# A change to a kernel

A Trainium2 kernel in Tile. Each change is traced through the code before it is run; then its result is given, and at the end why.

## The inputs

From the reference program:

~~~python
D_MODEL = 1024
BATCH = 1
SEQ = 2048
DEPTH = 1
D_MIX = D_MODEL
D_GLA = D_MIX // 2
D_MLA = D_MIX - D_GLA
GLA_HEADS = 4
GLA_DV = D_GLA // GLA_HEADS
GLA_DK = GLA_DV // 2
GLA_QK = GLA_HEADS * GLA_DK
GLA_GATE_RANK = 16
GLA_TAU = 16.0
GLA_CHUNK = 64
MLA_HEADS = 4
MLA_DV = D_MLA // MLA_HEADS
MLA_D_NOPE = 128
MLA_D_ROPE = 64
MLA_Q_RANK = 256
MLA_KV_RANK = 128
ROPE_THETA = 10000.0
Q_BLOCK = 128
RMS_EPS = 1e-6
LN_EPS = 1e-5
DEEPNORM_ALPHA = (2.0 * DEPTH) ** 0.25
DEEPNORM_BETA = (8.0 * DEPTH) ** -0.25
IN_SPLITS = (GLA_QK, GLA_QK, D_GLA, D_GLA, GLA_GATE_RANK, GLA_GATE_RANK,
             MLA_Q_RANK, MLA_KV_RANK, MLA_D_ROPE, D_MLA)
IN_COLS = sum(IN_SPLITS)
kernel_name = "hymba_gla_mla_deepnorm_encoder"
~~~

The reference program's inputs, by name, type and shape:

~~~text
x: float32 [1, 2048, 1024]
positions: int32 [1, 2048]
w_in: float32 [1, 1024, 2528]
gla_wg2_fwd: float32 [1, 16, 256]
gla_bg_fwd: float32 [1, 256]
gla_wg2_bwd: float32 [1, 16, 256]
gla_bg_bwd: float32 [1, 256]
gla_norm_g: float32 [1, 128]
mla_q_norm_g: float32 [1, 256]
mla_w_uq: float32 [1, 256, 768]
mla_kv_norm_g: float32 [1, 128]
mla_w_ukv: float32 [1, 128, 1024]
w_out: float32 [1, 1024, 1024]
ln_g: float32 [1, 1024]
ln_b: float32 [1, 1024]
~~~

## The kernel

This version passes the check below. Parts that the changes do not touch are left out, as marked.

~~~python
import math
from contextlib import ExitStack, contextmanager
import numpy as np
import concourse.bass as bass
import concourse.tile as tile
from concourse import mybir
F32 = mybir.dt.float32
F32R = mybir.dt.float32r
I32 = mybir.dt.int32
AF = mybir.ActivationFunctionType
ALU = mybir.AluOpType
AX = mybir.AxisListType
PSUM = bass.MemoryType.PSUM
DRAM = bass.MemoryType.DRAM
P = 128
S = 2048
D = 1024
NK = D // P
NCH = S // P
# ... lines 20 to 24 left out
A_PLACE = (0, 384, 768)
QB = 512
NQB = S // QB
NKT = S // P
# ... lines 29 to 58 left out
ENGINES = tuple(getattr(mybir.EngineType, n) for n in ("PE", "Activation", "DVE", "Pool", "SP"))
LATE_ORDER = ENGINES[1], ENGINES[3], ENGINES[4]
RND = 1.5 * 2.0 ** 23
SUM_DVE = (0, 1, 2, 5)
SUM_POOL = (3, 4, 6, 7)
PLACE = dict(
    copy=0.73,
    max=1.21,
    sub=(9.47, 8.65, 7.39, 7.37, 7.49, 6.63, 6.95, 7.44),
    exp=(10.18, 9.95, 7.63, 9.15, 8.26, 9.12, 7.84, 8.01),
    hi=(10.39, 10.41, 9.81, 10.32, 9.82, 10.74, 10.53, 10.47),
    lo=(11.99, 11.22, 11.21, 12.62, 11.98, 11.51, 10.87, 10.63),
    pv=(12.35, 12.1, 11.89, 12.65, 12.27, 12.25, 12.14, 11.45),
    acc=(12.45, 11.78, 12.32, 0, 10.57, 11.24, 10.03, 9.22),
    acc0=10.78,
    tmax=1.26,
    rmax=1.27,
    bmax=1.48,
    tot=11.2,
    tsum=12.04,
    rcp=13.55,
    keep=14.21,
    oh=12.34,
    ol=12.99,
    y=16.55,
    yc=16.9,
)
PLACE_LAST = dict(
    max=(1.21,) * 7 + (0.72,),
    copy=(0.73,) * 7 + (1.0,),
    sub=(9.67, 8.74, 8.38, 6.77, 10.45, 3.53, 9.53, 5.55),
    exp=(10.14, 9.35, 10.49, 8.31, 13.01, 14.59, 17.1, 18.05),
    hi=(10.43, 11.83, 12.21, 14.39, 15.18, 22.96, 28.7, 34.03),
    lo=(15.35, 16.07, 20.38, 20.41, 24.45, 25.82, 33.5, 36.25),
    pv=(16.29, 16.53, 21.45, 24.62, 26.22, 30.32, 41.89, 43.83),
    acc=(11.54, 13.81, 13.58, 13.82, 21.36, 25.57, 30.56, 39.92),
)
PRE_W, PRE_BLOCK = 4, 9
PLACE_OUT = dict(
    hi0=(-26.0, -16.05, -6.97, 34.17),
    lo0=(-23.84, -12.96, -6.1, 40.96),
    gate=(-20.72, -12.46, -4.41, 43.92),
    hi1=(-19.28, -11.15, 1.03, 47.74),
    lo1=(-16.82, -9.22, 22.19, 48.77),
    pre_hi=1.22,
    pre_lo=3.57,
    w_hi=0.74,
    w_step=6.49,
    w_lo=4.26,
    part=(1.05, 2.03, 5.45, 8.05, 10.24, 17.37, 21.96, 27.24),
    whole=(24.99, 55.73),
    sum=(38.16, 49.19),
)
# ... lines 112 to 122 stand in the diff
    ipd=(0.056, 0.811),
    Ob=(0.141, 0.861),
    tm=(0.532, 1.152),
    pqr=(0.849, 1.355),
    tq=(1.06, 1.482),
    xh=(-0.19, -0.054),
    sqO=(0.272, 0.988),
    rgl=(0.283, 1.029),
    sqm=(0.14, 0.858),
    rml=(0.352, 0.993),
    cq=(0.519, 1.042),
    ckv=(0.513, 1.1),
    vh=(0.732, 1.218),
    krsh=(0.45, 0.972),
    cqTh=(0.624, 1.184),
    ckvTh=(0.64, 1.277),
    krT=(0.848, 1.233),
    qrTh=(1.16, 1.587),
    oT=(0.392, 1.103),
    oib=(0.24, 0.881),
    ss=(0.278, 1.005),
    rgd=(0.359, 1.067),
    og=(0.391, 1.102),
    ssm=(0.277, 0.958),
    rmd=(0.401, 1.006),
    krf=(0.208, 0.848),
    cqTl=(0.758, 1.284),
    ckvTl=(0.687, 1.321),
    qrf=(0.853, 1.411),
    qrTl=(1.25, 1.687),
    xl=(-0.154, 0.109),
    M=(-0.337, 0.299),
    Sf1=(-0.582, 0.202),
    Sf2=(-0.48, 0.285),
    krfa=(0.262, 0.862),
    krsl=(0.456, 1.044),
    vl=(0.859, 1.227),
    qrfa=(0.95, 1.459),
    lS=(-0.504, 0.261),
    lq=(-0.391, -0.03),
    lo=(-0.5, 0.357),
    lu=(0.098, 0.639),
    lx=(-0.578, -0.186),
    soT=(1.119, 1.45),
    pz=(0.25, 0.306, 0.318, 0.429, 0.527, 0.531, 0.557, 0.559),
    gm1=0.823,
    gm2=0.832,
    gm3=0.837,
    gm4=0.845,
    sgm=1.17,
    pq=1.435,
    qah=1.501,
    qal=1.59,
    sqa=1.629,
    sqr=1.869,
    lset=-1.3,
    u15=-0.21,
    u14=0.25,
    wS=-0.163,
    wH=0.341,
    wL=0.47,
    pb0=-0.328,
    wa0=0.287,
    wh0=0.516,
    wl0=0.654,
    pb1=-0.256,
    wa1=-0.068,
    wh1=0.165,
# ... lines 191 to 196 stand in the diff
    ipd=(-0.491, 0.847),
    Ob=(0.066, 0.896),
    tm=(0.445, 1.143),
    pqr=(0.716, 1.336),
    tq=(1.11, 1.512),
    xh=(-0.3, 1.403),
    sqO=(0.469, 0.999),
    rgl=(0.603, 1.027),
    sqm=(0.073, 0.865),
    rml=(0.101, 0.976),
    cq=(0.33, 1.098),
    ckv=(0.414, 1.115),
    vh=(0.521, 1.151),
    krsh=(0.247, 0.988),
    cqTh=(0.547, 1.205),
    ckvTh=(0.483, 1.183),
    krT=(0.871, 1.252),
    qrTh=(1.276, 1.598),
    oT=(0.805, 1.172),
    oib=(0.459, 0.956),
    ss=(0.596, 1.015),
    rgd=(0.636, 1.064),
    og=(0.804, 1.171),
    ssm=(0.095, 0.913),
    rmd=(0.194, 1.009),
    krf=(-0.407, 0.869),
    cqTl=(0.579, 1.316),
    ckvTl=(0.54, 1.33),
    qrf=(0.968, 1.46),
    qrTl=(1.322, 1.703),
    xl=(1.031, 1.013),
    M=(-0.426, 0.04),
    Sf1=(-1.303, -0.0225),
    Sf2=(-0.613, -0.022),
    krfa=(-0.119, 0.94),
    krsl=(0.252, 1.09),
    vl=(0.627, 1.365),
    qrfa=(1.04, 1.476),
    lS=(-1.12, -1.093),
    lq=(-1.8, 0.09),
    lo=(-0.452, -1.813),
    lu=(0.24, -0.036),
    lx=(-3.463, 0.129),
    soT=(1.342, 1.45),
    pz=(-0.249, -0.195, -0.111, -0.018, 0.405, 0.452, 0.485, 0.622),
    gm1=0.643,
    gm2=0.815,
    gm3=0.82,
    gm4=0.83,
    sgm=1.056,
    pq=1.431,
    qah=1.57,
    qal=1.599,
# ... lines 250 to 252 left out
PLACE_C_LAST = dict(
# ... lines 254 to 258 left out
    tm=(0.495, 1.083),
    pqr=(0.749, 1.284),
# ... lines 261 to 266 left out
    cq=(0.463, 1.041),
    ckv=(0.35, 1.075),
    vh=(0.865, 1.252),
    krsh=(0.33, 0.782),
    cqTh=(0.52, 1.143),
    ckvTh=(0.714, 1.558),
    krT=(0.677, 1.11),
# ... lines 274 to 282 left out
    cqTl=(0.598, 1.211),
    ckvTl=(0.88, 1.703),
    qrf=(0.795, 1.556),
# ... lines 286 to 291 left out
    krsl=(0.395, 0.879),
    vl=(0.968, 2.242),
    qrfa=(0.871, 2.029),
# ... lines 295 to 316 left out
class K:
# ... lines 318 to 321 left out
    def hi(self, dst, src, eng="act"):
        nc = self.nc
        if eng == "act":
            return nc.scalar.activation(dst, src, AF.Copy).ins
        else:
            return nc.vector.tensor_copy(dst, src).ins
    def lo(self, dst, src, hi, eng="dve"):
        e = self.nc.vector if eng == "dve" else self.nc.gpsimd
        return e.tensor_tensor(dst, src, hi.bitcast(F32), ALU.subtract).ins
# ... lines 331 to 348 left out
    def part(self, name):
# ... lines 350 to 353 left out
        for i in traced[n:]:
            self.parts.setdefault((i.engine, name), []).append(i)
# ... lines 356 to 388 left out
    def load_w(self, pool, stage, src, ncols, tag, k, lo_eng="dve", hi_eng="act", bufs=None):
        wh = pool.tile([P, ncols], F32R, tag=f"{tag}h{k}", name=f"{tag}h{k}")
        wl = pool.tile([P, ncols], F32R, tag=f"{tag}l{k}", name=f"{tag}l{k}")
        st = stage.tile([P, ncols], F32, tag=f"st{ncols}", name=f"{tag}s{k}", bufs=bufs)
        self.nc.sync.dma_start(st, src)
        self.hi(wh, st, hi_eng)
        self.lo(wl, st, wh, lo_eng)
        return wh, wl
    def load_ws(self, pool, srcs, ncols, tag, on_pool=(), high_first=False):
        names = lambda p: [f"{tag}{p}{k}" for k in range(NK)]
        raw = [pool.tile([P, ncols], F32, tag=tag, name=n) for n in names("r")]
        for r, src in zip(raw, srcs):
            self.w_load = self.nc.sync.dma_start(r, src).ins
        yield
        wh = [pool.tile([P, ncols], F32R, tag=tag, name=n) for n in names("h")]
        W = []
        if high_first:
            for h, r in zip(wh, raw):
                self.hi(h, r)
        for k, n in enumerate(names("l")):
            wl = pool.tile([P, ncols], F32R, tag=tag, name=n)
            if not high_first:
                self.hi(wh[k], raw[k])
            self.lo(wl, raw[k], wh[k], "pool" if k in on_pool else "dve")
            W.append((wh[k], wl))
        yield W
    def load_x(self, c, name, n=1, parts=1):
        xs = []
        for j in range(n):
            xf = self.xfp.tile([P, NK, P], F32, tag="xf", name=f"{name}f{n * c + j}", bufs=2)
            for k in range(0, NK, NK // parts):
                ks = slice(k, k + NK // parts)
                self.nc.sync.dma_start(xf[:, ks], self.ins["xT"][n * c + j][:, ks])
            xs.append(xf)
        return xs
    def split_x(self, pool, xs, c, name, eng="pool", parts=1):
        n = len(xs)
        xh = pool.tile([P, NK, n, P], F32R, tag="xh", name=f"{name}h{c}", bufs=2)
        xl = pool.tile([P, NK, n, P], F32R, tag="xl", name=f"{name}l{c}", bufs=2)
        for j, xf in enumerate(xs):
            for k in range(0, NK, NK // parts):
                ks = slice(k, k + NK // parts)
                self.hi(xh[:, ks, j], xf[:, ks])
                self.lo(xl[:, ks, j], xf[:, ks], xh[:, ks, j], eng)
        return xh, xl
    def run(self):
        tc, nc, ins = self.tc, self.nc, self.ins
        with ExitStack() as top:
            cp = top.enter_context(tc.tile_pool(name="const", bufs=1))
            self.cp = cp
            dp = top.enter_context(tc.tile_pool(name="scr", bufs=1, space=DRAM))
            self.qd_s = [dp.tile([P, H * P], F32, name=f"qd_s{c}") for c in range(NCH)]
            self.oi_s = [dp.tile([P, H * P], F32, name=f"oi_s{c}") for c in range(NCH)]
            self.su_s = [dp.tile([P, H * P], F32, name=f"su_s{c}") for c in range(NCH)]
            self.u_s = [dp.tile([P, H * P], F32, name=f"u_s{c}") for c in range(NCH)]
# ... lines 444 to 449 stand in the diff
            self.ob_s = [dp.tile([P, H, QB], F32, name=f"ob_s{b}") for b in range(NQB)]
            ident = cp.tile([P, P], F32, name="ident")
            self.ident = ident
            self.gkv_c = cp.tile([P, 1], F32, name="gkv_c")
            self.gn_c = cp.tile([P, 1], F32, name="gn_c")
            self.cw = cp.tile([P, NCH, 3, H], F32, name="cw")
            psum = ExitStack()
            pspool = lambda n: psum.enter_context(tc.tile_pool(name=n, bufs=2, space=PSUM, reuse_waits="tile"))
            self.gp, self.ip, self.tr = pspool("gp"), pspool("ip"), pspool("tr")
            self.xfp = top.enter_context(tc.tile_pool(name="xfp", bufs=2, reuse_waits="tile"))
            edge = top.enter_context(tc.tile_pool(name="edge", bufs=1, side="right"))
            edge.tile([P, 8], F32, name="edge")
            self.keep = top.enter_context(tc.tile_pool(name="keep", bufs=1, side="right", reuse_waits="tile"))
            wgs = ExitStack()
            self.wgp = wgs.enter_context(tc.tile_pool(name="wgp", bufs=2 * NK + 1, side="right", reuse_waits="tile"))
            self.xab = wgs.enter_context(tc.tile_pool(name="xab", bufs=2, side="right"))
            self.wgate = []
            self.wl = None
            self.sweep_a()
            self.wz = top.enter_context(tc.tile_pool(name="wz", bufs=2 * NK + 1, reuse_waits="tile"))
            bcs = ExitStack()
            self.wm = bcs.enter_context(tc.tile_pool(name="wm", bufs=2 * NK + 1, reuse_waits="tile"))
            self.bc = bcs.enter_context(tc.tile_pool(name="bc", bufs=1, reuse_waits="tile"))
            self.wl = bcs.enter_context(tc.tile_pool(name="wl", bufs=2, reuse_waits="tile"))
            self.late_gates()
            wgs.close()
            rp = top.enter_context(tc.tile_pool(name="res", bufs=1, side="right", reuse_waits="tile"))
            self.ckvT_h = rp.tile([P, NKT, P], F32R, name="ckvT_h")
            self.ckvT_l = rp.tile([P, NKT, P], F32R, name="ckvT_l")
            self.kr = rp.tile([P, NKT, P], F32R, name="krs")
            self.vh = rp.tile([P, NKT, P], F32R, name="vh")
            self.vl = rp.tile([P, NKT, P], F32R, name="vl")
            self.sweep_c()
            bcs.close()
            psum.close()
            self.wof = top.enter_context(tc.tile_pool(name="wof", bufs=PRE_W, side="right", reuse_waits="tile"))
            self.attention()
    def rope_angles(self, pos_i, pos_f, invf, hpi):
        V = self.nc.vector
        V.tensor_copy(pos_f, pos_i)
        A, n, r2 = self.sin[:, :, 1, :], self.sin[:, :, 0, :], self.cos
        V.tensor_tensor(A, pos_f[:, :, None].to_broadcast([P, NCH, 32]),
                        invf[:, None, :].to_broadcast([P, NCH, 32]), ALU.mult)
        yield
        def nround(mod):
            V.tensor_scalar(n, A, 1.0 / mod, RND, ALU.mult, ALU.add)
            V.tensor_scalar(n, n, RND, None, ALU.subtract)
        def take(dst, c):
            V.scalar_tensor_tensor(dst, n, -c, dst, ALU.mult, ALU.add)
        twopi = 2.0 * math.pi
        big = twopi * 512.0
        m1, rest = _trunc(big, 11)
        m2, rest = _trunc(rest, 11)
        m3, m4 = _trunc(rest, 11)
        nround(big)
        take(A, m1)
        yield
        take(A, m2)
        V.tensor_scalar(r2, n, -m3, None, ALU.mult)
        take(r2, m4)
        yield
        p1, rest = _trunc(twopi, 15)
        p2, p3 = _trunc(rest, 15)
        nround(twopi)
        yield
        take(A, p1)
        take(A, p2)
        yield
        take(r2, p3)
        V.tensor_tensor(A, A, r2, ALU.add)
        yield
        nround(twopi)
        yield
        take(A, p1)
        take(A, p2)
        take(A, p3)
        yield
        V.tensor_scalar(A, A, 3.1415925, -3.1415925, ALU.min, ALU.max)
        V.memset(hpi, math.pi / 2)
        V.scalar_tensor_tensor(r2, A, -1.0, A, ALU.mult, ALU.max)
        yield
    def rope_tables(self, hpi):
        tc, nc, V = self.tc, self.nc, self.nc.vector
        keep = tc.keep_in_program_order
        keep(nc.scalar.activation(self.sin[:, :, 1, :], self.sin[:, :, 1, :], AF.Sin))
        keep(nc.scalar.activation(self.cos, self.cos, AF.Sin, scale=-1.0, bias=hpi))
        keep(nc.scalar.preload_act_table_set(EXP_LN))
        V.tensor_scalar(self.sin[:, :, 0, :], self.sin[:, :, 1, :], -1.0, None, ALU.mult)
    def sweep_a(self):
        tc, nc, ins, cp = self.tc, self.nc, self.ins, self.cp
        with ExitStack() as ctx:
# ... lines 541 to 558 left out
            with tc.tile_pool(name="sta", bufs=1, reuse_waits="tile") as sta:
# ... lines 560 to 564 left out
                for g, (_, n) in enumerate(A_GROUPS):
                    k = 0
                    for m in W_PIECES[g]:
                        if g == 0 and k in (0, NK // 2):
                            xs = slice(k, k + NK // 2)
# ... lines 570 to 573 left out
                        st = sta.tile([P, m, n], F32, name=f"was{g}_{k}")
                        nc.sync.dma_start(st, ins[f"wA{g}"][:, k:k + m])
                        ks, cs = slice(k, k + m), slice(A_PLACE[g], A_PLACE[g] + n)
                        with self.in_order(worder):
                            for e in [slice(j, j + 1) for j in range(m)] if g == 0 else [slice(0, m)]:
                                kh, kl = wah[:, ks, cs][:, e], wal[:, ks, cs][:, e]
                                ops = self.hi(kh, st[:, e]), self.lo(kl, st[:, e], kh)
                        k += m
                        wdone.append(ops)
                    if g == 1:
                        nc.sync.dma_start(self.ident, ins["ident"])
# ... lines 585 to 606 left out
            def step(i, steps):
                def after(g, k):
                    for n, d, *count in steps.get((g, k), ()):
# ... lines 610 to 629 left out
            step(0, {(1, 5): [("lrT", "cur")]})
# ... lines 631 to 633 left out
            for k, raw in enumerate(self.wgr):
# ... lines 635 to 646 left out
            for i in range(4, NCH):
                c = ch[i]["c"]
                with self.in_order(last):
# ... lines 650 to 655 left out
                    step(i, STEPS_A_FIRST if i == 4 else STEPS_A if c else STEPS_A_LAST)
# ... lines 657 to 670 left out
            self.xlate.append(self.split_x(self.xab, self.xraw, NCH - 2, "xb", "dve", 2))
# ... lines 672 to 676 left out
    def products(self, d, g, after=lambda g, k: None):
# ... lines 678 to 717 left out
    def turn(self, d, n, src):
        t = d["g1"].tile([P, H, 2, 32], F32, tag=f"{n}x", name=f"{n}x_{d['c']}")
        self.nc.vector.transpose(t.rearrange("p h a t -> p (h a t)"), src)
        dst = self.qk_s["qk".index(n)][d["c"]].rearrange("(a r) h (b t) -> b r h a t", a=2, b=4)
        for b in range(4):
            self.nc.sync.dma_start(dst[b], t[32 * b:32 * b + 32])
    def turned(self, d, n):
        t = d[f"{n}T"] = self.t512(d, f"{n}2", bufs=2)
        for r in (slice(0, 64), slice(64, 128)):
# ... lines 727 to 759 left out
    def ga_wg(self, k):
# ... lines 761 to 764 left out
        self.wgate.append((wh, wl))
# ... lines 766 to 790 left out
    def late_gate(self, c, xh, xl, pool):
# ... lines 792 to 796 left out
        self.ulate.append((self.u_s[c], self.sl))
# ... lines 798 to 801 left out
    def ga_lrT(self, d):
        nc, c = self.nc, d["c"]
        tp = d["tr"].tile([P, 512], F32, tag="tr", name=f"lrT{c}")
        nc.tensor.transpose(tp[:98, :P], d["lr"].bitcast(F32), self.ident)
        yield
        d["lrT"] = d["g1"].tile([98, P], F32R, tag="lrT", name=f"lrTs{c}")
        self.hi(d["lrT"], tp[:98, :P])
# ... lines 809 to 856 left out
    def ga_q(self, d):
        nc, c = self.nc, d["c"]
        qT = d.get("qT")
        if qT is None:
            qT = d["tr"].tile([P, H, P], F32, tag="tr", name=f"qT{c}")
            for h in range(H):
                nc.tensor.transpose(qT[:, h], d["q2"][:, h].rearrange("p a d -> p (a d)"), self.ident)
# ... lines 864 to 868 left out
    def ga_k(self, d):
        nc, c = self.nc, d["c"]
        kT = d.get("kT")
        if kT is None:
            kT = d["tr"].tile([P, H, P], F32, tag="tr", name=f"kT{c}")
            for h in range(H):
                nc.tensor.transpose(kT[:, h], d["k2"][:, h].rearrange("p a d -> p (a d)"), self.ident)
# ... lines 876 to 879 left out
    def ga_kt(self, d):
        nc, c = self.nc, d["c"]
        kt = d["tr"].tile([P, H, P], F32, tag="tr", name=f"kt{c}")
        for h in range(H):
            nc.tensor.transpose(kt[:, h], d["kd"][:, h], self.ident)
# ... lines 885 to 888 left out
    def ga_intra(self, d):
        nc, c = self.nc, d["c"]
        Ap = d["gp"].tile([P, 2, H, P], F32, tag="gp", name=f"Ap{c}")
        for h in range(H):
            for j, r in enumerate((slice(0, 64), slice(64, 128))):
# ... lines 894 to 910 left out
    def ga_state(self, d):
        nc, c = self.nc, d["c"]
        Sb, cw = d["Sb"], self.cw[:, c]
        lo, up = slice(0, 64), slice(64, 128)
# ... lines 915 to 929 left out
    def ga_bst(self, d):
        nc, c, Sb, cw = self.nc, d["c"], d["Sb"], self.cw[:, d["c"]]
        up = slice(64, 128)
# ... lines 933 to 940 left out
        self.store(c).dma_start(self.su_s[c][up], f2(Sm))
        yield
        if c > 0:
            nc.gpsimd.tensor_tensor(Sb[up], Sb[up], col(2), ALU.mult)
        yield
    def late_gates(self):
        tc, nc, ins, bc = self.tc, self.nc, self.ins, self.bc
        self.xch = bc.tile([P, NK, 2, P], F32R, name="xch")
        self.xcl = bc.tile([P, NK, 2, P], F32R, name="xcl")
        self.wqr_h = bc.tile([P, 2, 256], F32R, name="wqr_h")
        self.wqr_l = bc.tile([P, 2, 256], F32R, name="wqr_l")
        self.wabs_h = bc.tile([P, 2, H, P], F32R, name="wabs_h")
        self.wabs_l = bc.tile([P, 2, H, P], F32R, name="wabs_l")
        wm = self.load_ws(self.wm, [ins["wB"][k, :, 512:960] for k in range(NK)], 448, "wm", high_first=True)
        wz = self.load_ws(self.wz, [ins["wB"][k, :, 960:1472] for k in range(NK)], 512, "wz", high_first=True)
        next(wm)
        next(wz)
        xc = self.load_x(0, "xc")
        with self.after(self.w_load):
            xc += self.load_x(1, "xc")
        with self.part("wm"):
            self.Wm = next(wm)
        self.late_gate(NCH - 1, *self.xlate[0], self.ip)
        with self.part("c0"):
            self.split_c(xc[0], 0, "dve")
        with self.part("c1"):
            self.split_c(xc[1], 1, "dve")
        self.late_gate(NCH - 2, *self.xlate[1], self.gp)
        with self.part("wz"):
            self.Wz = next(wz)
        self.tail = {e: self.merge(e, names) for e, names in zip(ENGINES[1:], (TAIL_ACT, TAIL_DVE))}
    def split_c(self, xf, j, eng="pool"):
        self.hi(self.xch[:, :, j], xf)
        self.lo(self.xcl[:, :, j], xf, self.xch[:, :, j], eng)
    def sweep_c(self):
        with ExitStack() as ctx:
            self.w1 = ctx.enter_context(self.tc.tile_pool(name="wk2", bufs=1, reuse_waits="tile"))
            self.sm = ctx.enter_context(self.tc.tile_pool(name="smc", bufs=2, reuse_waits="tile"))
            chunks = [dict(c=c, j=c % 2, st=c // 2) for c in range(NCH)]
            steps = [dict(st=st, ch=chunks[2 * st:2 * st + 2]) for st in range(NCH // 2)]
            for d in chunks:
                d["step"] = steps[d["st"]]
            self.Sf = None
            todo = []
            def put(n, st, fn, *a, j=None):
                last = st == len(steps) - 1
                p = PLACE_C[n]
                p = (last and PLACE_C_LAST.get(n)) or (not st and PLACE_C_FIRST.get(n)) or p
                todo.append((st + (p if j is None else p[j]), len(todo), fn, a))
            for n in SETUP_C:
                put(n, 0, getattr(self, "su_" + n))
            for s in steps:
                for n in range(8):
# ... lines 994 to 1005 stand in the diff
                    fn(*a)
    def su_lset(self):
        nc, ins, w1 = self.nc, self.ins, self.w1
        self.gq = self.bc.tile([P, 2], F32, name="gq")
        self.gkv_b = w1.tile([P, H, P], F32, tag="oT", name="gkv_b", bufs=2)[:, 0]
        t1 = w1.tile([P, 2, 512], F32, tag="qa", name="wkr")
        self.wkT = t1[:, 0].rearrange("p (h l) -> p h l", h=H)
        self.wqr = t1[:, 1].rearrange("p (c d) -> p c d", c=2)
        self.wqT = w1.tile([P, H, 256], F32, tag="gm", name="wqT")
        for t, n in ((self.gq, "gq_col"), (self.gkv_b, "gkv_bc"), (self.wqr, "wqr"), (self.wkT, "wkT"),
                     (self.wqT, "wqT"), (self.gkv_c, "gkv_col"), (self.gn_c, "gn_col")):
            nc.sync.dma_start(t, ins[n])
        self.wa = [None, None]
    def su_u15(self):
        self.nc.sync.dma_start(*self.ulate[0])
    def su_u14(self):
        self.nc.sync.dma_start(*self.ulate[1])
    def su_wS(self):
        nc, gq, wqr = self.nc, self.gq, self.wqr
        nc.scalar.activation(gq, gq, AF.Copy, scale=QK_SCALE)
        for ct in range(2):
            nc.scalar.activation(wqr[:, ct], wqr[:, ct], AF.Copy, scale=gq[:, ct:ct + 1])
    def su_wH(self):
        self.hi(self.wqr_h, self.wqr)
    def su_wL(self):
        self.lo(self.wqr_l, self.wqr, self.wqr_h, "pool")
    def absorb_w(self, ct):
        pa = self.pa = self.tr.tile([P, H, P], F32, tag="tr", name=f"pabs{ct}")
        for h in range(H):
            self.nc.tensor.matmul(pa[:, h], self.wqT[:, h, ct * P:(ct + 1) * P], self.wkT[:, h], start=True, stop=True)
        self.wa[ct] = pa
    def scale_w(self, ct):
        wa = self.w1.tile([P, H, P], F32, tag=f"qrT{'hl'[ct]}", name=f"wabs{ct}")
        self.nc.vector.scalar_tensor_tensor(wa, self.wa[ct], self.gq[:, ct:ct + 1],
                                            self.gkv_b[:, None, :].to_broadcast([P, H, P]), ALU.mult, ALU.mult)
        self.wa[ct] = wa
    def high_w(self, ct):
        self.hi(self.wabs_h[:, ct], self.wa[ct])
    def low_w(self, ct):
        self.lo(self.wabs_l[:, ct], self.wa[ct], self.wabs_h[:, ct], "pool")
    su_pb0, su_pb1 = (lambda self, ct=ct: self.absorb_w(ct) for ct in range(2))
    su_wa0, su_wa1 = (lambda self, ct=ct: self.scale_w(ct) for ct in range(2))
    su_wh0, su_wh1 = (lambda self, ct=ct: self.high_w(ct) for ct in range(2))
    su_wl0, su_wl1 = (lambda self, ct=ct: self.low_w(ct) for ct in range(2))
    def c_pz(self, s, n):
        last = s["st"] == NCH // 2 - 1
        if n == 0:
            s["pz"] = self.gp.tile([P, H, 256], F32, tag="gp", name=f"pz{s['st']}")
        order = [(h, k) for h in range(H) for k in range(NK)]
        if last:
            order = [(h, k) for p in range(2) for k in range(NK) for h in (p, p + 2)]
        x2 = lambda t, k: t[:, k].rearrange("p a t -> p (a t)")
        part = [(h, k, p) for h, k in order[4 * n:4 * n + 4] for p in range(3)]
        if n == 0 and s["st"]:
# ... lines 1060 to 1065 left out
    def c_gm1(self, s):
        s["gm"] = self.w1.tile([P, H, 256], F32, tag="gm", name=f"gm{s['st']}")
# ... lines 1068 to 1074 left out
    def of_step(self, s):
        return s["st"] // 2, slice((s["st"] % 2) * 256, (s["st"] % 2) * 256 + 256)
# ... lines 1077 to 1079 left out
    def c_pq(self, s):
        pq = s["pq"] = self.gp.tile([P, H, 256], F32, tag="gp", name=f"pq{s['st']}")
# ... lines 1082 to 1086 left out
    def c_qah(self, s):
        s["qh"] = self.w1.tile([P, H, 256], F32R, tag="qa", name=f"qah{s['st']}")
        self.hi(s["qh"], s["pq"])
    def c_qal(self, s):
        s["ql"] = self.w1.tile([P, H, 256], F32R, tag="gm", name=f"qal{s['st']}")
        self.lo(s["ql"], s["pq"], s["qh"])
    def c_sqa(self, s):
        b, qs = self.of_step(s)
        for t, dst in zip((s["qh"], s["ql"]), self.qa_s[b]):
            self.nc.sync.dma_start(dst[:, :, qs], t.bitcast(F32))
    def c_sqr(self, s):
        b, qs = self.of_step(s)
        for t, dst in zip(s["qrT"], self.qr_s[b]):
            for pr in range(2):
                self.nc.sync.dma_start(dst[2 * pr:2 * pr + 2, :, qs].rearrange("h d t -> (h d) t"),
                                       t[:, pr].rearrange("p a t -> p (a t)").bitcast(F32))
    def c_lx(self, d):
        d["xf"], = self.load_x(d["c"], "xc")
    def c_xh(self, d):
        self.hi(self.xch[:, :, d["j"]], d["xf"])
    def c_xl(self, d):
        self.lo(self.xcl[:, :, d["j"]], d["xf"], self.xch[:, :, d["j"]], "pool")
    def c_ip(self, d, n):
        if n == 0:
            d["pm"] = self.ip.tile([P, 512], F32, tag="ip", name=f"ipm{d['c']}")
        order = [(p, k) for k in range(NK) for p in range(2)] + [(2, k) for k in range(NK)]
        if not d["st"]:
            order = [(p, k) for k in range(NK) for p in range(3)]
        for p, k in order[6 * n:6 * n + 6]:
            x = (self.xch, self.xch, self.xcl)[p]
            self.nc.tensor.matmul(d["pm"][:, :448], x[:, k, d["j"]], self.Wm[k][p % 2],
                                  start=(p, k) == order[0], stop=(p, k) == order[-1])
    def c_sqm(self, d):
        sq = self.w1.tile([P, 256], F32, tag="sqm", name=f"sqm{d['c']}")
        ss = d["ssm"] = self.sm.tile([P, 2], F32, tag="ssm", name=f"ssm{d['c']}")
        Ac = self.nc.scalar
        Ac.activation(sq, d["pm"][:, 0:256], AF.Square, accum_out=ss[:, 0:1])
        Ac.activation(sq[:, 0:P], d["pm"][:, 256:384], AF.Square, accum_out=ss[:, 1:2])
    def c_ssm(self, d):
        for i, n in ((0, 256), (1, 128)):
            ss = d["ssm"][:, i:i + 1]
            self.nc.vector.tensor_scalar(ss, ss, 1.0 / n, RMS_EPS, ALU.mult, ALU.add)
    def c_rml(self, d):
        d["rm"] = self.rsqrt_a(self.sm, d["ssm"], 2, f"rm{d['c']}", d["pm"][:, 448:])
    def c_rmd(self, d):
        d["rm"] = self.rsqrt_b(*d["rm"])
    def c_cq(self, d):
        d["cq"] = self.w1.tile([P, 256], F32, tag="cq", name=f"cq{d['c']}")
        self.nc.scalar.activation(d["cq"], d["pm"][:, 0:256], AF.Copy, scale=d["rm"][:, 0:1])
    def c_ckv(self, d):
        d["ckv"] = self.w1.tile([P, P], F32, tag="ckv", name=f"ckv{d['c']}")
        self.nc.scalar.activation(d["ckv"], d["pm"][:, 256:384], AF.Copy, scale=d["rm"][:, 1:2])
    def c_krf(self, d):
        d["kr"] = self.w1.tile([P, 1, 64], F32, tag="krf", name=f"krf{d['c']}")
        d["krt"] = self.rope(d["kr"], d["pm"][:, 384:448].rearrange("p (h d) -> p h d", h=1), d["c"], 1)
    def c_krfa(self, d):
        self.nc.gpsimd.tensor_tensor(d["kr"], d["kr"], d["krt"], ALU.add)
    def c_krsh(self, d):
        d["krs"] = self.w1.tile([P, 2, 64], F32R, tag="krs", name=f"krs{d['c']}")
        self.hi(d["krs"][:, 0], d["kr"][:, 0])
    def c_krsl(self, d):
        self.lo(d["krs"][:, 1], d["kr"][:, 0], d["krs"][:, 0], "pool")
    def c_vh(self, d):
# ... lines 1150 to 1160 stand in the diff
            for p in "hl":
                s[f"cqT_{p}"] = self.w1.tile([P, 2, 2, P], F32R, tag=f"cqT_{p}", name=f"cqT_{p}{d['st']}")
        self.hi(s["cqT_h"][:, :, d["j"]], d["tm"][:, 0:2])
    def c_cqTl(self, d):
        s, j = d["step"], d["j"]
        self.lo(s["cqT_l"][:, :, j], d["tm"][:, 0:2], s["cqT_h"][:, :, j])
    def c_ckvTh(self, d):
        self.hi(self.ckvT_h[:, d["c"]], d["tm"][:, 2])
    def c_ckvTl(self, d):
        self.lo(self.ckvT_l[:, d["c"]], d["tm"][:, 2], self.ckvT_h[:, d["c"]])
    def c_krT(self, d):
        self.hi(self.kr[:, d["c"]], d["tm"][:, 3])
    def c_pqr(self, d):
        pq = d["pqr"] = self.tr.tile([P, 512], F32, tag="tr", name=f"pqr{d['c']}")
        s, j = d["step"], d["j"]
        for ct in range(2):
            self.mm3(pq[:, :256], s["cqT_h"][:, ct, j], s["cqT_l"][:, ct, j], self.wqr_h[:, ct], self.wqr_l[:, ct],
                     start=(ct == 0), stop=(ct == 1))
    def c_qrf(self, d):
        d["qr"] = self.w1.tile([P, H, 64], F32, tag="qrf", name=f"qrf{d['c']}")
        d["qrt"] = self.rope(d["qr"], d["pqr"][:, :256].rearrange("p (h d) -> p h d", h=H), d["c"], H)
    def c_qrfa(self, d):
        self.nc.gpsimd.tensor_tensor(d["qr"], d["qr"], d["qrt"], ALU.add)
    def c_tq(self, d):
        tq = d["tq"] = self.tr.tile([P, 4, P], F32, tag="tr", name=f"tq{d['c']}")
        for pr in range(2):
            self.nc.tensor.transpose(tq[:, pr], d["qr"][:, 2 * pr:2 * pr + 2].rearrange("p h d -> p (h d)"), self.ident)
    def c_qrTh(self, d):
        s = d["step"]
        if "qrT" not in s:
            s["qrT"] = [self.w1.tile([P, 2, 2, P], F32R, tag=f"qrT{p}", name=f"qrT{p}{d['st']}") for p in "hl"]
        self.hi(s["qrT"][0][:, :, d["j"]], d["tq"][:, 0:2])
    def c_qrTl(self, d):
        qrT, j = d["step"]["qrT"], d["j"]
        self.lo(qrT[1][:, :, j], d["tq"][:, 0:2], qrT[0][:, :, j])
    def gl_load(self, d, tag, src):
        d[tag] = self.wl.tile([P, H, P], F32, tag=tag, name=f"{tag}{d['c']}", bufs=3 if tag == "ub" else 2)
        self.nc.sync.dma_start(d[tag].rearrange("p h t -> p (h t)"), src[d["c"]])
    def c_lS(self, d):
        self.gl_load(d, "SU", self.su_s)
    def c_lq(self, d):
        self.gl_load(d, "qdb", self.qd_s)
    def c_lo(self, d):
        self.gl_load(d, "oib", self.oi_s)
    def c_lu(self, d):
        self.gl_load(d, "ub", self.u_s)
    def c_Sf1(self, d):
        d["Sf"], self.Sf = self.Sf, self.w1.tile([64, H, P], F32, tag="Sf", name=f"Sf{d['c']}", bufs=2)
        cw = self.cw[0:64, d["c"]]
        if d["c"]:
            self.nc.gpsimd.tensor_tensor(self.Sf, d["Sf"], cw[:, 2, :, None].to_broadcast([64, H, P]), ALU.mult)
    def c_Sf2(self, d):
        if d["c"]:
            self.nc.gpsimd.tensor_tensor(self.Sf, self.Sf, d["SU"][0:64], ALU.add)
# ... lines 1215 to 1222 left out
    def c_Ob(self, d):
        t = self.gp.tile([P, 2, H, P], F32, tag="gp", name=f"Ob{d['c']}")
        d["Ob"], d["rp"] = t[:, 0], t[:, 1, 0]
# ... lines 1226 to 1229 left out
    def c_sqO(self, d):
        d["og"] = self.w1.tile([P, H, P], F32, tag="og", name=f"og{d['c']}", bufs=2)
        self.nc.scalar.activation(d["og"], d["Ob"], AF.Square)
    def c_ss(self, d):
        V = self.nc.vector
        ss = d["ss"] = self.sm.tile([P, H], F32, tag="ss", name=f"ss{d['c']}")
        V.tensor_reduce(d["rp"][:, :H], d["og"], AX.X, ALU.add)
        V.tensor_scalar(ss, d["rp"][:, :H], 1.0 / P, RMS_EPS, ALU.mult, ALU.add)
    def c_rgl(self, d):
        d["rg"] = self.rsqrt_a(self.sm, d["ss"], H, f"rg{d['c']}", d["rp"][:, H:])
# ... lines 1240 to 1245 left out
    def c_oT(self, d):
        f2 = lambda t: t.rearrange("p h t -> p (h t)")
        d["oT"] = self.w1.tile([P, H, P], F32, tag="oT", name=f"oT{d['c']}", bufs=2)
        self.nc.vector.transpose(f2(d["oT"]), f2(d["og"]))
    def c_soT(self, d):
        t = d["oT"].rearrange("p h (a t) -> p h a t", a=4)
        dst = self.oa_s[d["c"]].rearrange("(a r) h (b t) -> b r h a t", a=4, b=4)
        for b in range(4):
            self.nc.sync.dma_start(dst[b], t[32 * b:32 * b + 32])
    def rope(self, dst, src, c, n):
        V = self.nc.vector
        t = self.w1.tile([P, n, 2, 32], F32, tag=f"rope{n}", name=f"rope{n}_{c}")
        s4 = src.rearrange("p h (a d) -> p h a d", a=2)
        cos = self.cos[:, c, None, :].to_broadcast([P, 2 * n, 32])
        V.tensor_tensor(dst.rearrange("p h (a d) -> p (h a) d", a=2),
                        src.rearrange("p h (a d) -> p (h a) d", a=2), cos, ALU.mult)
# ... lines 1262 to 1276 left out
    def attention(self):
# ... lines 1278 to 1280 left out
        NP = NKT // 2
        with ExitStack() as ctx:
# ... lines 1283 to 1291 left out
            def fetch(i):
                h, b = blocks[i]
                q = stt[i]["q"] = []
                for p, src in zip("hl", self.qa_s[b]):
                    q.append(qp.tile([P, QB], F32R, tag="wz", name=f"q{p}{i}"))
                    nc.sync.dma_start(q[-1].bitcast(F32), src[:, h])
                for p, src in zip("hl", self.qr_s[b]):
                    q.append(qp.tile([P, QB], F32R, tag="wz", name=f"r{p}{i}"))
                    for r in (slice(0, 64), slice(64, 128)):
                        nc.sync.dma_start(q[-1][r].bitcast(F32), src[h])
            def scores(i, j):
# ... lines 1303 to 1305 left out
                for e in range(2):
                    kh, kl, kr = (t[:, 2 * j + e] for t in (self.ckvT_h, self.ckvT_l, self.kr))
# ... lines 1308 to 1310 left out
                    mm(ps[:, e], kr, rh, start=False, stop=False)
                    mm(ps[:, e], kr, rl, start=False, stop=True)
# ... lines 1313 to 1316 left out
            def smax(i, j):
# ... lines 1318 to 1320 left out
                src = s if i == 0 else ps
                if j == 0:
                    d["rm"] = self.keep.tile([P, QB], F32, tag="rm", name=f"rm{i}")
                    V.tensor_tensor(d["rm"], src[:, 0], s[:, 1], ALU.max)
                else:
                    for e in range(2):
                        V.tensor_tensor(d["rm"], src[:, e], d["rm"], ALU.max)
            def tmax(i):
                d = stt[i]
                d["x"] = pX.tile([P, 4, P], F32, tag="x", name=f"mx{i}")
                for e in range(4):
                    nc.tensor.transpose(d["x"][:, e], d["rm"][:, e * P:(e + 1) * P], self.ident)
# ... lines 1333 to 1336 left out
            def bmax(i):
                d = stt[i]
                d["mb"] = pM.tile([P, QB], F32, tag="mb", name=f"mb{i}")
                for e in range(4):
                    nc.tensor.transpose(d["mb"][:, e * P:(e + 1) * P], d["mc"][:, e:e + 1].to_broadcast([P, P]),
                                        self.ident)
# ... lines 1343 to 1373 left out
            def pv(i, j):
# ... lines 1375 to 1378 left out
                for e in range(2):
                    kt = 2 * j + e
                    self.mm3(d["o"], self.vh[:, kt], self.vl[:, kt], ph[:, e], pl[:, e],
                             start=(kt == 0), stop=(kt == NKT - 1))
# ... lines 1383 to 1393 left out
            def tsum(i):
                d = stt[i]
                d["x"] = close(i, [P, 4, P], f"sx{i}", (pA, "ap"))
                for e in range(4):
                    nc.tensor.transpose(d["x"][:, e], d["as"][:, 0, e * P:(e + 1) * P], self.ident)
# ... lines 1399 to 1407 left out
            def turn(i):
                d = stt[i]
                t = pA.tile([P, QB], F32, tag="ap", name=f"rt{i}")
                nc.tensor.transpose(t[0:4, 0:P], d["rc"], self.ident)
# ... lines 1412 to 1425 left out
            def y(i):
# ... lines 1427 to 1429 left out
                hs = slice(h * P, (h + 1) * P)
# ... lines 1431 to 1447 left out
            todo = []
            def put(place, fn, *a):
                todo.append((place, len(todo), fn, a))
# ... lines 1451 to 1455 left out
            for i in range(nb):
                for j in range(NP):
                    t = NP * i + j
                    put(t, scores, i, j)
                    for n, f in (("copy", copy), ("max", smax), ("sub", sub), ("exp", exp), ("hi", phi), ("lo", plo),
                                 ("pv", pv), ("acc", acc)):
                        if n != "acc" or j != SUM_POOL[0] or i == nb - 1:
                            put(t + at(n, i, j), f, i, j)
                put(NP * i + at("acc0", i), acc0, i)
                for n, f in (("tmax", tmax), ("rmax", rmax), ("bmax", bmax)) + {nb - 1: (), nb - 2: own_late}.get(i, own):
                    put(NP * i + NP - 1 + at(n, i), f, i)
                if i + 2 < nb:
                    put(NP * i + 4.05, fetch, i + 2)
            out = PLACE_OUT
            end = NP * nb
            for k in range(NK):
# ... lines 1472 to 1477 left out
                if k == 0:
                    put(hi - 6, op.fetch_w, k)
                put(hi, op.split_hi, k)
                put(lo, op.split_lo, k)
                if k + 1 < NK:
                    put(lo + 0.01, op.fetch_w, k + 1)
                else:
                    put(max(lo, end + 26) + 0.02, op.load_ln)
                put(end + out["part"][k], lambda k: [op.part(o, k) for o in first[:2]], k)
            for c, o in enumerate(first):
                put(end + (out["lo1"][c - 1] + 0.01 if c else out["hi0"][0] - 6), op.load, o)
                for j in range(2):
                    put(end + out[f"hi{j}"][c], op.hi, o, j)
                    put(end + out[f"lo{j}"][c], op.lo, o, j)
                put(end + out["gate"][c], op.gate, o)
            for c in range(2):
                put(end + out["sum"][c] - 0.01, op.load_res, first[c])
                for n in range(2):
                    put(end + out["sum"][c], op.residual, first[c], n)
                    for k in range(NK):
                        put(end + out["whole"][c] + 0.3 * (NK * n + k), op.part, first[2 + c], k, (n,))
            last = {}
            for _, _, fn, a in sorted(todo, key=lambda e: e[:2]):
                with self.in_order(last):
                    fn(*a)
            late = dict(last)
            fixed = lambda: self.in_order(late, LATE_ORDER)
            rest = {c: o for c, o in enumerate(first)}
# ... lines 1506 to 1547 left out
class OutProj:
# ... lines 1549 to 1553 left out
    def slot(self, name, dt=F32):
# ... lines 1555 to 1577 left out
    def load(self, o):
        kern, nc, c = self.k, self.nc, o["c"]
        b, cs = c // 4, slice((c % 4) * P, (c % 4 + 1) * P)
        of = o["of"] = kern.xfp.tile([P, 2, 4, P], F32, tag="xf", name=f"of{c}")
# ... lines 1582 to 1587 left out
        nc.sync.dma_start(gr[:, 0], kern.gm_s[b][:, :, cs])
        nc.sync.dma_start(gr[:, 1], kern.r_s[b][:, :, cs].to_broadcast([P, 4, P]))
        nc.sync.dma_start(of[:, 1], kern.ob_s[b][:, :, cs])
        o["oh"], o["ol"] = [], []
    def gate(self, o):
        of, gr = o["of"], o["gr"]
        for n in range(2):
            self.nc.gpsimd.tensor_tensor(of[:, 1], of[:, 1], gr[:, n], ALU.mult)
    def hi(self, o, j):
        o["oh"].append(self.qp.tile([P, 4, P], F32R, tag="wz", name=f"oh{o['c']}_{j}"))
        self.k.hi(o["oh"][j], o["of"][:, j])
    def lo(self, o, j):
        o["ol"].append(self.qp.tile([P, 4, P], F32R, tag="wz", name=f"ol{o['c']}_{j}"))
# ... lines 1601 to 1629 left out
    def last_product(self, o):
        c = o["c"]
        tiles = [self.ps.tile([P, 2, 512], F32, tag="pS", name=f"po{c}")[:, 0]]
# ... lines 1633 to 1636 left out
        for i, cs in enumerate((slice(0, 512), slice(512, 768), slice(768, 1024))):
            ps = tiles[i][:, :cs.stop - cs.start]
            for k in range(NK):
                wh, wl = self.W[k]
                self.k.mm3(ps, o["oh"][k // 4][:, k % 4], o["ol"][k // 4][:, k % 4], wh[:, cs], wl[:, cs],
                           start=(k == 0), stop=(k == NK - 1))
            rr = f2(o["rr"])[:, cs]
            self.nc.vector.scalar_tensor_tensor(rr, f2(o["xr"])[:, cs], ALPHA, ps, ALU.mult, ALU.add)
# ... lines 1645 to 1667 left out
def layouts(inputs):
# ... lines 1669 to 1672 left out
    q, k, v, gate, lrf, lrb, cq, ckv, kr, mg = (slice(cols[i], cols[i + 1]) for i in range(10))
# ... lines 1674 to 1678 left out
    for n, (c0, m) in enumerate(A_GROUPS):
        a[f"wA{n}"] = wA[:, :, c0:c0 + m]
    a["wB"] = cat(gate, cq, ckv, kr, mg).reshape(NK, P, 1472)
# ... lines 1682 to 1706 left out
    a["ident"] = np.eye(P, dtype=np.float32)
# ... lines 1708 to 1729 left out
~~~

## The check

Each version is built for the chip and then run in the instruction-level simulator with its race detector on. The run must end, and the outputs must be finite and agree with the reference within bounds. A version can fail by a data race, a semaphore race, a deadlock, NaN or inf, wrong values, a read of memory that it has not written, or a refusal by the build. The simulator fills memory that was never written with NaN and refuses most reads of bytes that still belong to an earlier tile. Tile gives a tile its slot at its first write; tiles of one tag take their slots in the order in which the code first writes them, while other ready work may be reordered; a deadlock over slots is found when the kernel is built. The race detector takes semaphore waits and drains, with what follows from them, as order. Queue order serves between TensorE's matmuls and transposes, except in the row-tile case below; on another engine it does not order a compute instruction's write after an earlier compute instruction's read, whatever the distance. It also counts as data races, when nothing orders them, two engines on one PSUM bank and 32-partition quadrant, reads included; two matmuls from different row tiles of one tiling mode into one bank and quadrant; and two Pool instructions in which different Q7 cores both read or both write the same 16 partitions, the cores being counted from each operand's start partition. A wait on an engine's compute instruction covers its earlier compute instructions. Most reads of SBUF or PSUM bytes last written under another tensor's name are refused, padding included.

## Change 1, to the kernel above

~~~diff
--- before.py
+++ after.py
@@ -112,11 +112,15 @@
 SETUP_C = ("lset", "u15", "u14", "wS", "wH", "wL", "pb0", "wa0", "wh0", "wl0", "pb1", "wa1", "wh1", "wl1")
 STEP_C = ("gm1", "gm2", "gm3", "gm4", "sgm", "pq", "qah", "qal", "sqa", "sqr")
 CHUNK_C = ("lx", "xh", "xl", "lS", "lq", "lo", "lu", "sqm", "ssm", "rml", "rmd", "cq", "ckv", "krf", "krfa",
-    "krsh", "krsl", "vh", "vl", "tm", "cqTh", "cqTl", "ckvTh", "ckvTl", "krT", "pqr", "qrf", "qrfa",
+    "krsh", "krsl", "vh", "vl", "kvx", "tm", "cqTh", "cqTl", "ckvTh", "ckvTl", "krT", "pqr", "qrf", "qrfa",
     "tq", "qrTh", "qrTl", "Sf1", "Sf2", "M", "Ob", "oib", "sqO",
     "ss", "rgl", "rgd", "og", "oT", "soT")
 FETCH_C = ("lx", "xh", "xl")
+LAST_C = ("ckvTh", "ckvTl", "krT")
+KV_LOADS = ((0, 12, 6.98), (12, 14, 7.99))
 PLACE_C = dict(
+    skv=1.65,
+    kvx=(1.02, 1.44),
     ipa=(-0.08, 0.695),
     ipb=(-0.014, 0.701),
     ipc=(0.026, 0.723),
@@ -191,6 +195,8 @@
     wl1=0.556,
 )
 PLACE_C_FIRST = dict(
+    skv=1.66,
+    kvx=(0.95, 1.5),
     ipa=(-1.874, 0.381),
     ipb=(-1.582, 0.655),
     ipc=(-0.643, 0.818),
@@ -444,6 +450,7 @@
             self.qa_s = [[dp.tile([P, H, QB], F32, name=f"q{p}_s{b}") for p in "hl"] for b in range(NQB)]
             self.qr_s = [[dp.tile([H, 64, QB], F32, name=f"r{p}_s{b}") for p in "hl"] for b in range(NQB)]
             self.gm_s = [dp.tile([P, H, QB], F32, name=f"gm_s{b}") for b in range(NQB)]
+            self.kv_s = dp.tile([P, NCH, 3, P], F32, name="kv_s")
             self.oa_s = [dp.tile([P, H, P], F32, name=f"oa_s{c}") for c in range(NCH)]
             self.qk_s = [[dp.tile([64, H, P], F32, name=f"{n}_s{c}") for c in range(NCH)] for n in ("qx", "kx")]
             self.r_s = [dp.tile([1, H, QB], F32, name=f"r_s{b}") for b in range(NQB)]
@@ -994,12 +1001,19 @@
                     put("pz", s["st"], self.c_pz, s, n, j=n)
                 for n in STEP_C:
                     put(n, s["st"], getattr(self, "c_" + n), s)
+                if s["st"] < len(steps) - 1:
+                    put("skv", s["st"], self.c_skv, s)
             for d in chunks:
                 for n in range(4):
                     put("ip" + "abcd"[n], d["st"], self.c_ip, d, n, j=d["j"])
                 for n in CHUNK_C:
+                    late = d["st"] == len(steps) - 1
+                    if n in (LAST_C if not late else ("kvx",)):
+                        continue
                     if (d["st"] or n not in FETCH_C) and (d["c"] < NCH - 1 or n not in ("Sf1", "Sf2")):
                         put(n, d["st"], getattr(self, "c_" + n), d, j=d["j"])
+            for a, b, place in KV_LOADS:
+                todo.append((place, len(todo), self.kv_load, (slice(a, b),)))
             last = dict(self.tail)
             for _, _, fn, a in sorted(todo, key=lambda e: e[:2]):
                 with self.in_order(last):
@@ -1150,11 +1164,28 @@
         self.hi(self.vh[:, d["c"]], d["ckv"])
     def c_vl(self, d):
         self.lo(self.vl[:, d["c"]], d["ckv"], self.vh[:, d["c"]], "pool")
+    def c_kvx(self, d):
+        s = d["step"]
+        if "kvx" not in s:
+            s["kvx"] = self.w1.tile([P, 2, 3, P], F32, tag="kvx", name=f"kvx{d['st']}")
+        for i, src in enumerate((self.vh[:, d["c"]], self.vl[:, d["c"]], d["krs"].rearrange("p a d -> p (a d)"))):
+            self.nc.vector.transpose(s["kvx"][:, d["j"], i], src.bitcast(F32))
+    def c_skv(self, s):
+        t = s["kvx"].rearrange("p a i (m t) -> p (a i) m t", m=4)
+        c = 2 * s["st"]
+        dst = self.kv_s[:, c:c + 2].rearrange("(m r) a i (b t) -> b r (a i) m t", m=4, b=4)
+        for b in range(4):
+            self.nc.sync.dma_start(dst[b], t[32 * b:32 * b + 32])
+    def kv_load(self, cs):
+        for i, t in enumerate((self.ckvT_h, self.ckvT_l, self.kr)):
+            self.nc.sync.dma_start(t[:, cs].bitcast(F32), self.kv_s[:, cs, i])
     def c_tm(self, d):
         tp = d["tm"] = self.tr.tile([P, 4, P], F32, tag="tr", name=f"tm{d['c']}")
-        for i, src in enumerate((d["cq"][:, 0:P], d["cq"][:, P:2 * P], d["ckv"],
-                                 d["krs"].rearrange("p a d -> p (a d)").bitcast(F32))):
-            self.nc.tensor.transpose(tp[:, i], src, self.ident)
+        src = (d["cq"][:, 0:P], d["cq"][:, P:2 * P])
+        if d["st"] == NCH // 2 - 1:
+            src += d["ckv"], d["krs"].rearrange("p a d -> p (a d)").bitcast(F32)
+        for i, e in enumerate(src):
+            self.nc.tensor.transpose(tp[:, i], e, self.ident)
     def c_cqTh(self, d):
         s = d["step"]
         if "cqT_h" not in s:
~~~

### Trace

1. The diff, in order.
- `CHUNK_C` gains `kvx` after `vl`. `LAST_C` and `KV_LOADS` are new. `PLACE_C` gains `skv=1.65` and `kvx=(1.02, 1.44)`.
- `PLACE_C_FIRST` gains `skv=1.66` and `kvx=(0.95, 1.5)`.
- `self.kv_s`: a new DRAM tile [128, 16, 3, 128].
- `sweep_c`: `skv` for steps 0 to 6. Steps 0 to 6 drop `ckvTh`, `ckvTl` and `krT`; step 7 drops `kvx`. Two `kv_load` calls are added.
- `c_kvx`: three DVE transposes into a `w1` tile, tag `kvx`, reading `vh`, `vl` and `krs`. `c_skv` stores it and `kv_load` fetches it back.
- `c_tm`: two PE transposes in steps 0 to 6, four in step 7.

2. Is the layout right? VectorE transposes 32x32 blocks only, so `kvx[32b+r, 32m+t] = src[32b+t, 32m+r]`. The wanted value is `T[32m+r, 32b+t] = src[32b+t, 32m+r]`. The store's `"(m r) a i (b t) -> b r (a i) m t"` puts `t[32b+r, (a i), m, t]` at `kv_s[32m+r, c+a, i, 32b+t]`, which is that value. The merge `(a i)` is legal: the stride of a is 384 = 3·128. Shapes are [32, 6, 4, 32] on both sides. The values also match: `vh` and `vl` are the high and low parts of `ckv`, and `krs` is the [hi 64, lo 64] that the fourth PE transpose took. Layout closed.

3. Is every byte of `ckvT_h`, `ckvT_l` and `kr` written? `kv_load` covers chunks 0 to 11 at 6.98 and 12 to 13 at 7.99. Chunks 14 and 15 (step 7) keep `LAST_C`, and `c_tm` still gives them planes 2 and 3. The store of step 5 is at 6.65, before 6.98; the store of step 6 is at 7.65, before 7.99. The DRAM tile is tracked, so each load waits for its stores. The load through `.bitcast(F32)` has the form that `fetch` already uses. Closed.

4. Is the `kvx` slot safe? `w1` has bufs=1, so 3072 bytes in one slot. Step s first writes at s+1.02 and is read at s+1.65; step s+1 first writes at s+2.02. For step 0: 0.95, then 1.66, then 2.02. In order. The pool total cannot be formed from the printed lines.

5. Which older tile lives longer now? `krs` was read last by `tm`; now in steps 0 to 6 `kvx` reads it instead. Its allocation is `self.w1.tile([P, 2, 64], F32R, tag="krs", ...)` with no `bufs`, so one slot. Previously in a middle step: `krsh` j0 at 0.45, `tm` j0 at 0.532, and `krsh` j1 at 0.972, so the read came before the next tile's first write. Now `kvx` j0 is at 1.02, after `krsh` j1 at 0.972. The question is whether that inversion only delays or makes a cycle.

6. Step 1 by hand, chunks 2 and 3, from `PLACE_C`:
- 1.972 ACT: `krsh` of chunk 3, the first write of `krs3`. It needs the slot of `krs2`, which is released only after all accessors of `krs2`.
- 1.988 ACT: `sqO` of chunk 3, `nc.scalar.activation(d["og"], d["Ob"], AF.Square)`.
- 2.005 DVE: `ss` of chunk 3, `V.tensor_reduce(d["rp"][:, :H], d["og"], ...)`.
- 2.02 DVE: `kvx` of chunk 2, whose third transpose reads `krs2`.

Each entry runs under `with self.in_order(last)`. Its body is left out, but `last = dict(self.tail)`, and `self.tail` is keyed by `ENGINES[1:]` zipped with `TAIL_ACT` and `TAIL_DVE`, so ACT and DVE are both held in the sorted order. The narrower set `LATE_ORDER` is passed only in attention.

The loop: `krsh3` waits for the release of `krs2`; that waits for `kvx2`; on DVE `kvx2` follows `ss3`; `ss3` reads `og3` from `sqO3`; on ACT `sqO3` follows `krsh3`. Every edge stands in printed lines, apart from the body of `in_order`. ScalarE and VectorE are strict FIFO queues as well, as the Trainium skill's PSUM page states, so neither can slip past once the order is set.

7. Could a second slot break the loop? `krs` has none: `og` and `oT` pass `bufs=2`, `krs` does not, and `w1` is opened with `bufs=1`. Could `kvx2` be scheduled earlier than `ss3`? Only if DVE order were not kept.

8. Step 0: `kvx` j0 at 0.95 precedes `krsh` j1 at 0.988, so that pair is fine. `kvx` j1 at 1.5 falls after `krsh` of chunk 2 at 1.45. The printed DVE work between is `qrf` of chunk 1 at 1.46, which reads `pqr` from earlier work, so no loop shows there. The j1 pair of a middle step is fine: 1.44 against the next 1.45. At step 7, `krsh` of chunk 14 is at 7.33 and `kvx` of chunk 13 at 7.44, again inverted.

9. Other places. `src.bitcast(F32)` in a DVE transpose is SBUF to SBUF at four bytes. `vh` and `vl` are resident tiles, and `vl` (0.859, 1.227) precedes `kvx` (1.02, 1.44). In step 0, `vl` is at 0.627 and 1.365, before 0.95 and 1.5. Nothing is read unwritten. Dropping planes 2 and 3 of `tm` removes only reads that were dropped with them.

10. Weighing: data layout, coverage and the `kvx` slot hold. The fault is the single `krs` slot, held by chunk 2's tile until a DVE transpose that is ordered behind work which needs ACT to pass the blocked `krsh`. It recurs for the even chunk of steps 1 to 6 and does not depend on timing. The forecast is a deadlock over slots, found at build; the remaining doubt is the unseen body of `in_order`.

Verdict before the run: it deadlocks (chance of passing: 10 in 100).

### Result

The version deadlocked.

~~~text
DeadlockException: Deadlock detected!
Tile krs3_4615 (needed by I-4616, InstActivation from kernel.py::331) is waiting for a slot of tag 'krs' of pool 'wk2' (bufs=1); all of that tag's slots are held by krs2_4438.
If the tiles on a line above must be live at the same time, raise bufs= for their tag or give some of them another tag.
  line 1758, in kernel: build(nc, arrays)
  line 1751, in build: with tile.TileContext(nc) as tc:
~~~

## Trying a fix

Step 6 found this loop: `krs3_4615`, first written by the InstActivation I-4616 of `krsh`, waits for the one slot (bufs=1) of tag `krs` in pool `wk2`, held by `krs2_4438` until `kvx` has read it. The repair must give `krs` a second slot.

~~~diff
--- before.py
+++ after.py
@@ -1157,5 +1157,5 @@
         self.nc.gpsimd.tensor_tensor(d["kr"], d["kr"], d["krt"], ALU.add)
     def c_krsh(self, d):
-        d["krs"] = self.w1.tile([P, 2, 64], F32R, tag="krs", name=f"krs{d['c']}")
+        d["krs"] = self.w1.tile([P, 2, 64], F32R, tag="krs", name=f"krs{d['c']}", bufs=2)
         self.hi(d["krs"][:, 0], d["kr"][:, 0])
     def c_krsl(self, d):
~~~

With two slots `krs3` at 1.972 needs only `krs1`, read by `kvx` at 1.5; `krs4` at 2.45 needs `krs2`, read at 2.02. At the end `krs14` at 7.33 needs `krs12`, read at 7.02, and `krs15` at 7.782 needs `krs13`, read at 7.44. Every release comes earlier in the placed order. The slot costs 512 bytes per partition beside the 3072 of `kvx`; the pool total is not printed, so space is the main risk. Chance of passing: 88 in 100.

The patched version was refused by the build.

~~~text
ValueError: Unable to balance aps with more than 3 dims for APs kv_s_144 and kvx0_4205 with shapes [32, 6, 4, 32] and [32, 24, 1, 32]; aps [[6144, 32], [128, 6], [196608, 4], [1, 32]] and [[768, 32], [32, 24], [1, 1], [1, 32]]
  Generated at kernel.py:1178
  line 1758, in kernel: build(nc, arrays)
  line 1751, in build: with tile.TileContext(nc) as tc:
~~~

### A second try, on top of the first

The slot deadlock is gone, and a fault that it hid now shows: the store in `c_skv`, added by the change, has too many dims to balance. The message's first pattern is `kv_s`: r steps 6144 = 16·3·128, `(a i)` steps 128 over 6, m steps 196608 = 32·6144, t steps 1. As 6·128 = 768 is not 6144, r and `(a i)` cannot merge, so four dims remain. In `c_soT` and `turn` a row of the DRAM tile is H·128, so r and h do merge there. The `kvx0_4205` pattern is [32, 24, 1, 32] because its `(a i)` and m merge. A repair must leave at most three dims. One DMA per m gives [32, 6, 32] on both sides and keeps `kv_s` and `kv_load` unchanged.

~~~diff
--- before.py
+++ after.py
@@ -1176,5 +1176,6 @@
         dst = self.kv_s[:, c:c + 2].rearrange("(m r) a i (b t) -> b r (a i) m t", m=4, b=4)
         for b in range(4):
-            self.nc.sync.dma_start(dst[b], t[32 * b:32 * b + 32])
+            for m in range(4):
+                self.nc.sync.dma_start(dst[b, :, :, m], t[32 * b:32 * b + 32, :, m])
     def kv_load(self, cs):
         for i, t in enumerate((self.ckvT_h, self.ckvT_l, self.kr)):
~~~

Each store now has three dims with equal counts, 32, 6 and 32, and the sixteen per step cover the same bytes as the four before. `kv_load` reads [128, 12, 128] at steps 6144, 384 and 1, three dims already. The stores number 112 in all instead of 28, each tracked on `kv_s` and `kvx`. What remains is a fault in the simulated run that two refusals have kept out of sight. Chance of passing: 87 in 100.

The patched version passed the check.

The run confirms the two hunks together: the slot wait is gone and the stores balance, which makes the patch a cure for the check. No run tested the three-dim store without the second slot, and the patched version was not run on a chip. The change is kept whole; the price is a second `krs` slot and 112 stores instead of 28. The printed `c_soT` and `turn` need no mending, since their dims merge. The first try said that the repair must give `krs` a second slot, which is too strict: placing `kvx` of the even chunk ahead of the odd chunk's `krsh` would remove the inversion in steps 1 to 6 as well, though no run tried it.

## Why change 1 failed

The rule that decides the first fault comes from the check text: a tile takes its slot at its first write, so with one slot that write waits for the older tile's last use, and the build deadlocks if that use waits in turn, through data or an engine's order, for the write. An inverted place alone may only delay: `krsh` of chunk 2 is placed before `kvx` of chunk 1, and `krs2` still got its slot. The read in `tm`, ahead of the next `krsh`, protected these lines.

The second rule comes from the build: a DMA's patterns must balance in at most three dims. Only dims whose steps chain can merge; `(a i)` merging by itself does not make r merge with it.

On a chip. The build stops while the instructions are being ordered, so no program exists and nothing reaches a chip.

The trace in hindsight. Step 6 decided it, after step 5 found the inversion; its places recount exactly. It rested on the unprinted body of `in_order`; the deadlock fits the order assumed there, without naming `ss3` or `sqO3`. Step 8's claim that chunk 2 meets no loop is borne out, since `krs2` did get its slot. Step 2 had the values right but closed too early: it checked that `(a i)` merges and not how many dims remain for the DMA. The patched version, which keeps that mapping, bears out the layout and the coverage of steps 2 and 3.

To carry over. When a change moves a tile's last read to a later place, compare that place with the first write of the tile of its tag that comes `bufs` tiles later; if the order is inverted, follow the data waits and the engines' order where the kernel fixes it, as `in_order` does here, for a cycle back to that read. For each new DMA, also count the dims that remain after merging.
